# A change to a kernel

A Trainium2 kernel in raw Bass. Each change is traced through the code before it is run; then its result is given, and at the end why.

## The inputs

From the reference program:

~~~python
D_MODEL = 1024
BATCH = 1
SEQ = 256
DEPTH = 2
HEAD_DIM = 64
FOX_HEADS = 8
SB_HEADS = 8
DIFF_HEADS = 4
DIFF_VDIM = 2 * HEAD_DIM
FOX_WIDTH = FOX_HEADS * HEAD_DIM
SB_WIDTH = SB_HEADS * HEAD_DIM
DIFF_QK_WIDTH = DIFF_HEADS * 2 * HEAD_DIM
DIFF_V_WIDTH = DIFF_HEADS * DIFF_VDIM
BRANCH_WIDTH = 512
N_BRANCHES = 3
Q_BLOCK = 128
FFN_DIM = 3584
N_EXPERTS = 8
TOP_K = 2
RMS_EPS = 1e-6
ALIBI_MAX_BIAS = 8.0
N_DENSE = (DEPTH + 1) // 2
N_MOE = DEPTH // 2
SPLIT_SIZES = (FOX_WIDTH, FOX_WIDTH, FOX_WIDTH, FOX_HEADS,
               SB_WIDTH, SB_WIDTH, SB_WIDTH,
               DIFF_QK_WIDTH, DIFF_QK_WIDTH, DIFF_V_WIDTH,
               N_BRANCHES * D_MODEL)
IN_DIM = sum(SPLIT_SIZES)
kernel_name = 'hybrid_fox_stickbreak_diffattn_moe_block'
_drawn_inputs = setup_inputs
def setup_inputs(seed: int = 0) -> dict:
    key = jax.random.key(seed)
    ks = jax.random.split(key, 20)
    f32 = jnp.float32
    def nrm(k, shape, s):
        return jax.random.normal(k, shape, f32) * s
    return {
        'x': nrm(ks[0], (BATCH, SEQ, D_MODEL), 1.0),
        'c': nrm(ks[1], (BATCH, D_MODEL), 1.0),
        'w_ada': nrm(ks[2], (DEPTH, 2, D_MODEL, 3 * D_MODEL), D_MODEL ** -0.5),
        'b_ada': nrm(ks[3], (DEPTH, 2, 3 * D_MODEL), 0.01),
        'norm_g': 1.0 + nrm(ks[4], (DEPTH, 4, D_MODEL), 0.02),
        'w_in': nrm(ks[5], (DEPTH, D_MODEL, IN_DIM), D_MODEL ** -0.5),
        'fox_f_bias': 2.0 + nrm(ks[6], (DEPTH, FOX_HEADS), 0.5),
        'diff_lambda': nrm(ks[7], (DEPTH, 4, HEAD_DIM), 0.1),
        'diff_subln_g': 1.0 + nrm(ks[8], (DEPTH, DIFF_VDIM), 0.02),
        'w_branch': nrm(ks[9], (DEPTH, N_BRANCHES, BRANCH_WIDTH, D_MODEL), BRANCH_WIDTH ** -0.5),
        'w_out': nrm(ks[10], (DEPTH, D_MODEL, D_MODEL), D_MODEL ** -0.5),
        'ffn_w_gate': nrm(ks[11], (N_DENSE, D_MODEL, FFN_DIM), D_MODEL ** -0.5),
        'ffn_w_up': nrm(ks[12], (N_DENSE, D_MODEL, FFN_DIM), D_MODEL ** -0.5),
        'ffn_w_down': nrm(ks[13], (N_DENSE, FFN_DIM, D_MODEL), FFN_DIM ** -0.5),
        'moe_router': nrm(ks[14], (N_MOE, D_MODEL, N_EXPERTS), D_MODEL ** -0.5),
        'moe_w_gate': nrm(ks[15], (N_MOE, N_EXPERTS, D_MODEL, FFN_DIM), D_MODEL ** -0.5),
        'moe_w_up': nrm(ks[16], (N_MOE, N_EXPERTS, D_MODEL, FFN_DIM), D_MODEL ** -0.5),
        'moe_w_down': nrm(ks[17], (N_MOE, N_EXPERTS, FFN_DIM, D_MODEL), FFN_DIM ** -0.5),
    }
def setup_inputs(seed=0):
    import zlib
    import numpy as np
    out = dict(_drawn_inputs(seed))
    spreads = {}
    factors = {}
    for name, (base, spread) in spreads.items():
        noise = np.random.default_rng([zlib.crc32(name.encode()), seed]).standard_normal(out[name].shape)
        drawn = base * np.exp(spread * noise) if base else spread * noise
        out[name] = __import__('jax').numpy.asarray(drawn.astype(out[name].dtype))
    for name, factor in factors.items():
        out[name] = (out[name] * factor).astype(out[name].dtype)
    return out
~~~

## The kernel

This version passes the check below. Parts that the changes do not touch are left out, as marked.

~~~python
import math
from contextlib import ExitStack
import concourse.bass as bass
from concourse import mybir
F32 = mybir.dt.float32
F32R = mybir.dt.float32r
I32 = mybir.dt.int32
ACT = mybir.ActivationFunctionType
ALU = mybir.AluOpType
AX = mybir.AxisListType
P = 128
D = 1024
SEQ = 256
TILES = SEQ // P
KC = D // P
HEAD = 64
NE = 8
FFN = 3584
NB = 512
# ... lines 20 to 40 left out
MAX_OVER = 3
# ... lines 42 to 44 left out
FT = 4
# ... lines 46 to 50 left out
SMALL = P // 2
# ... lines 52 to 58 left out
PAIRS = 3
LARGE_RANK = PAIRS + 1
NEXT_LARGE = NE + MAX_OVER + 4
# ... lines 62 to 98 left out
    for pair, at in enumerate(PAIR_AT):
        ev.append((at, "pair", 2 * pair))
    for k, at in enumerate(SCORE_AT):
# ... lines 102 to 133 left out
def build(nc, x, c, w_ada, b_ada, norm_g, w_in, fox_f_bias, diff_lambda, diff_subln_g, w_branch,
# ... lines 135 to 137 left out
    with ctx:
# ... lines 139 to 192 left out
        zero_r = sb("zero_r", [P, NB], F32R)
# ... lines 194 to 259 left out
        by_load = sb("by_load", [P, 5, NE], into=moe_stack)
        compared = sb("compared", [P, NE, NE], into=moe_stack)
        pick_rows = sb("pick_rows", [P, TILES, P], into=moe_stack)
        slots = sb("slots", [P, P], into=moe_stack)
        rt = sb("rt", [P, 20, TILES, NE], into=moe_stack)
        route = sb("route", [P, 2, TILES, NE], into=moe_stack)
        rank = sb("rank", [P, TILES, NE], into=moe_stack)
        index = sb("index", [P, NE], into=moe_stack)
        rs = sb("rs", [P, 16, TILES], into=moe_stack)
        row_f = sb("row_f", [P, 2, TILES], into=moe_stack)
        row_i = sb("row_i", [P, 2, TILES], I32, into=moe_stack)
# ... lines 271 to 273 left out
        expert_f = sb("expert_f", [P, 20], into=moe_stack)
        expert_i = sb("expert_i", [P, 20], I32, into=moe_stack)
# ... lines 276 to 282 left out
        BLANK = ([(slot_rows, b) for b in range(1, NE + MAX_OVER)]
# ... lines 284 to 334 left out
        row_ready, xT_filled = sem("row_ready"), sem("xT_filled")
# ... lines 336 to 339 left out
        count_read, xg_modulated = sem("count_read"), sem("xg_modulated")
        full_by_act, full_by_dve = sem("full_by_act"), sem("full_by_dve")
        count_done, passes_ready, moeconst_ready = sem("count_done"), sem("passes_ready"), sem("moeconst_ready")
# ... lines 343 to 351 left out
        MIX_AT = [0, MIX_UNITS + PASS_UNITS]
# ... lines 353 to 487 left out
        def _(sp):
# ... lines 489 to 493 left out
            def load_piece(p, s, part, c0):
# ... lines 495 to 497 left out
                row = w[c0] if isinstance(c0, int) else w[bass.ds(c0, 1)].rearrange("o p n -> p (o n)")
# ... lines 499 to 510 left out
            def load_start(half, k):
                rows = ada_rows(0)[k][:, 0:2 * D].rearrange("p (a n) -> p a n", a=2)
                sp.dma_start(ada_start[:, k, :, half_cols(half)], rows[:, :, half_cols(half)]
                             ).then_inc(start_landed[half * KC + k], 16)
            def mixer(layer):
                p = 0
                for i in range(MIX_UNITS):
# ... lines 518 to 542 left out
                    if layer == 0 and i >= 16 and i % 4 == 0 and i // 4 - 4 < len(BLANK):
                        rows, b = BLANK[i // 4 - 4]
# ... lines 545 to 547 left out
            def ffn(u0, w_gate, w_up, w_down):
# ... lines 549 to 551 left out
                def down(at, step, f):
                    rows = w_down.rearrange("(f r) n -> f r n", r=NB)
                    rows = rows[f] if isinstance(f, int) else rows[bass.ds(f, 1)].rearrange("o r n -> (o r) n")
                    for k in range(4):
                        load_unit((u0 + at + k, step), chunks(rows)[
                            :, UC * (k % 2):UC * (k % 2 + 1), NB * (k // 2):NB * (k // 2 + 1)])
# ... lines 558 to 580 left out
            def block_of(rows, b):
                rows = rows.rearrange("(b p) n -> b p n", p=P)
# ... lines 583 to 594 left out
            def load_rows_small(rows):
                sp.dma_start(xrow_s[0:SMALL], block_of(slot_rows, rows)[0:SMALL]).then_inc(xrow_landed, 16)
            def load_rows_large(rows):
                sp.dma_start(xrow[:], block_of(slot_rows, rows)).then_inc(xrow_landed, 16)
            def store_large(pas, rows):
                sp.wait_ge(out_copied, pass_no(pas))
                sp.wait_ge(rows_zeroed, 16 * len(BLANK))
                sp.dma_start(block_of(out_rows, rows), e_out[:]).then_inc(out_stored, 16)
            def store_small(pas, rows):
                sp.wait_ge(small_copied, 2 * pass_no(pas))
                sp.dma_start(block_of(out_rows, rows), e_out_s[:]).then_inc(out_stored, 16)
            def moe(pas, e, rows=None, begun=0):
                first = pas is FIRST_PASS
                for i in range(begun, MOE_UNITS):
# ... lines 609 to 613 left out
                    if first and i == 20:
                        sp.sem_inc(out_free, 1)
                    if first and i == 25:
                        sp.wait_ge(rows_spread, 64)
                        load_rows_small(LARGE_RANK + 1)
                        load_rows_large(1)
                    if not first and i == 12:
                        store_large(pas, rows[0])
                    if not first and i == 14:
                        store_small(pas, rows[1])
                    if not first and i == 20:
                        sp.wait_ge(out_stored, pass_no(pas) * 32)
                        sp.sem_inc(out_free, 1)
            def joint(pas, e_small, e_large, last_small, last_large, next_small, next_large):
                no = pass_no(pas)
                for i, (who, kind, b, k) in enumerate(JOINT_LIST):
# ... lines 630 to 642 left out
                    if i == 30:
                        sp.wait_ge(out_stored, no * 32)
                        sp.sem_inc(out_free, 1)
# ... lines 646 to 666 left out
            def expert_at(r):
                return sp.value_load(expert_i[0:1, r:r + 1], min_val=0, max_val=NE - 1)
            def block_at(r, top=NE + MAX_OVER - 1):
                return sp.value_load(expert_i[0:1, r:r + 1], min_val=0, max_val=top)
            moe(FIRST_PASS, 0, begun=MOE_RAW // 2)
            sp.wait_ge(passes_ready, 1)
            dummy = NE + MAX_OVER
            for p in range(1, PAIRS + 1):
                joint((p, -1), expert_at(LARGE_RANK + p), expert_at(p), LARGE_RANK + p - 1 if p > 1 else dummy, p - 1,
                      LARGE_RANK + p + 1 if p < PAIRS else 1, p + 1 if p < PAIRS else block_at(NEXT_LARGE))
            final = sp.value_load(expert_i[0:1, NE + MAX_OVER:NE + MAX_OVER + 1], min_val=PAIRS + 1,
                                  max_val=PAIRS + 1 + MAX_OVER)
            for j in range(MAX_OVER):
                with sp.If(final > PAIRS + 1 + j):
                    joint((PAIRS + 1 + j, -1), 0, expert_at(NE + j), dummy if j else LARGE_RANK + PAIRS,
                          NE + j - 1 if j else PAIRS, 1, block_at(NEXT_LARGE + 1 + j))
            before_last = block_at(NE + MAX_OVER + 1)
            before_small = block_at(NE + MAX_OVER + 3, NE + MAX_OVER)
            pairs = sp.value_load(expert_i[0:1, NE + MAX_OVER + 2:NE + MAX_OVER + 3], min_val=PAIRS,
                                  max_val=PAIRS + MAX_OVER)
            moe((pairs, 1), expert_at(LARGE_RANK), (before_last, before_small))
# ... lines 688 to 692 left out
        def _(pool):
# ... lines 694 to 699 left out
            own(nc.gpsimd.affine_select(out=ident[:], in_=ident[:], compare_op=ALU.not_equal, fill=1.0,
                                        base=0, pattern=[[-1, P]], channel_multiplier=1))
            own(nc.gpsimd.affine_select(out=tri[:], in_=ones[:], compare_op=ALU.is_ge, fill=0.0,
                                        base=0, pattern=[[1, P]], channel_multiplier=-1))
            nc.gpsimd.affine_select(out=tri_strict[:], in_=ones[:], compare_op=ALU.is_gt, fill=0.0,
                                    base=0, pattern=[[1, P]], channel_multiplier=-1).then_inc(consts_ready, 1)
            for layer in range(2):
# ... lines 707 to 713 left out
                own(nc.gpsimd.affine_select(out=key_rows[:], in_=key_rows[:], compare_op=ALU.is_ge, fill=0.0,
                                            base=-16, pattern=[[0, 1]], channel_multiplier=1))
                own(nc.gpsimd.affine_select(out=key_rows[:], in_=key_rows[:], compare_op=ALU.is_ge, fill=0.0,
                                            base=31, pattern=[[0, 1]], channel_multiplier=-1))
# ... lines 718 to 721 left out
                for mask, op in ((fox_mask[:, 0:P], ALU.is_ge), (fox_mask[:, 2 * P:3 * P], ALU.is_ge),
                                 (maskf[:], ALU.is_gt)):
                    own(nc.gpsimd.affine_select(out=mask, in_=zeros[:, 0:P], compare_op=op,
                                                fill=MASKED, base=0, pattern=[[-1, P]], channel_multiplier=1))
                for b in range(TILES):
                    at = distf[:, b * P:(2 * b + 1) * P]
                    own(nc.gpsimd.iota(at, pattern=[[1, (b + 1) * P]], base=-b * P, channel_multiplier=-1,
                                       allow_small_or_imprecise_dtypes=True))
                    own(nc.gpsimd.affine_select(out=at, in_=at, compare_op=ALU.is_ge, fill=MASKED, base=b * P,
# ... lines 731 to 737 left out
            pool.wait_ge(y_squared, 12)
            own(nc.gpsimd.memset(route[:], 0.0))
            own(nc.gpsimd.iota(slots[:], pattern=[[1, P]], base=0, channel_multiplier=0,
                               allow_small_or_imprecise_dtypes=True))
            own(nc.gpsimd.iota(rank[:], pattern=[[0, TILES], [-1, NE]], base=NE, channel_multiplier=0,
                               allow_small_or_imprecise_dtypes=True))
            own(nc.gpsimd.iota(index[:], pattern=[[1, NE]], base=0, channel_multiplier=0,
                               allow_small_or_imprecise_dtypes=True))
# ... lines 746 to 753 stand in the diff
            for t in range(TILES):
# ... lines 755 to 760 stand in the diff
                    nc.gpsimd.indirect_dma_start(out=y_rows[:, q, t], out_offset=None, in_=out_rows,
                                                 in_offset=row_at(q, t)).then_inc(back_landed[t], 16)
        @block.tensor
        def _(pe):
            mm = nc.tensor.matmul
            def unit(u, banks, stationary, c0, opens, closes, between=None):
                whi, wlo = w_slot(u)
                pe.wait_ge(lo_ready, place(u) + 1)
# ... lines 769 to 938 left out
            def mixer(layer):
# ... lines 940 to 1026 left out
                def products(n, chunk, banks, opens=False):
                    for b in (1, 0):
                        keys = (b + 1) * P
                        for half in range(2):
                            rows = slice(half * HEAD, (half + 1) * HEAD)
# ... lines 1032 to 1147 left out
            def ffn(u0):
# ... lines 1149 to 1157 left out
                def down(at, step):
                    for c in range(HALF):
                        for k in range(2):
                            unit((u0 + at + 2 * c + k, step), downs[c], act_sta, UC * k, False, False)
# ... lines 1162 to 1199 left out
            def group(pas, kind, f, units=range(4)):
                banks = {"g": [4] if f == FT - 1 else [4, 5], "u": [5] if f == FT - 1 else [6, 7], "d": [0, 1]}[kind]
                hi_rows, lo_rows = (eT_hi_end, eT_lo_end) if f == FT - 1 else (eT_hi, eT_lo)
                total = 2 if f == FT - 1 else 4
# ... lines 1204 to 1224 left out
            def moe(pas, last_one=False):
# ... lines 1226 to 1245 left out
                for f in (1, 2):
# ... lines 1247 to 1252 left out
                    if f == 1:
                        if first:
                            pe.wait_ge(count_read, 1)
# ... lines 1256 to 1282 left out
            def joint(pas):
                no = pass_no(pas)
                def units(who, kind, b, which=range(4)):
                    base = {"L": 4, "S": 6}[who]
# ... lines 1287 to 1466 left out
            pe.wait_ge(passes_ready, 1)
# ... lines 1468 to 1476 left out
        def _(act):
# ... lines 1478 to 1564 left out
            def last_close():
                for t in range(TILES):
                    for b in range(HALF):
# ... lines 1568 to 1570 left out
                        act.sem_inc(block_squared, 1)
# ... lines 1572 to 1579 left out
            def first_norm(half):
                scaled = scale_ready if half else first_scaled
                b = 2 * half
                act.wait_ge(scaled, 1)
# ... lines 1584 to 1589 left out
                act.wait_ge(scaled, 2)
# ... lines 1591 to 1605 left out
            def mixer(layer):
                heads0, uses0 = NH * layer, NT * layer
                base = MIX_AT[layer]
                def job_wait(j):
                    act.wait_ge(unit_used, base + JOB_END[layer][j] + 1)
# ... lines 1611 to 1722 left out
                def splits(at, step, k):
                    for i in range(k):
                        split((u0 + at + i, step))
# ... lines 1726 to 1746 left out
            def moe(pas, last_one=False):
                first, no = pas is FIRST_PASS, pass_no(pas)
                def splits(lo, hi):
                    moe_splits(pas, lo, hi)
# ... lines 1751 to 1785 left out
                if last_one:
                    act.wait_ge(out_free, no + 1)
                    act.sem_inc(rows_final, 1)
# ... lines 1789 to 1822 left out
            def gathered_small_high(no):
                act.wait_ge(xg_s_half, 2 * no + 1)
                go(xg_s[:, :, 0:SMALL], full_s[:], ACT.Copy).then_inc(xg_s_half, 1)
# ... lines 1826 to 1988 left out
            act.wait_ge(passes_ready, 1)
# ... lines 1990 to 2000 left out
        def _(dve):
            own = Own(dve, dve_own)
            tt, ts, stt = nc.vector.tensor_tensor, nc.vector.tensor_scalar, nc.vector.scalar_tensor_tensor
            copy = nc.vector.tensor_copy
            reduce = nc.vector.tensor_reduce
            def split(u):
                dve.wait_ge(hi_ready, place(u) + 1)
                whi, wlo = w_slot(u)
                tt(wlo, raw_slot(u)[1], whi.bitcast(F32), ALU.subtract).then_inc(lo_ready, 1)
# ... lines 2010 to 2014 left out
            def piece(p, s, part, c0, bias=None):
# ... lines 2016 to 2018 left out
                total = ada_sum[:, region(s, part)]
# ... lines 2020 to 2025 left out
                if bias is not None:
                    dve.wait_ge(ada_used, p[0] + 1)
                    dve.sem_inc(bias_used, 1)
# ... lines 2029 to 2033 left out
            def scale(s, i):
                dve.wait_ge(mod_summed, 2 * s + i + 1)
                sums = ps[:, sums_bank(s, i), i * KC:(i + 1) * KC]
                if i == 0:
                    stt(mod_col[:, 0], sums, 1.0, g_col[:, :, s], ALU.add, ALU.mult).then_inc(scale_ready, 1)
                else:
                    copy(mod_col[:, 1], sums).then_inc(scale_ready, 1)
# ... lines 2041 to 2044 left out
            def add_rows(s, t):
                dve.wait_ge(y_scaled, 4 * s + 2 * t + 2)
                dve.wait_ge(rstd_ready, rows_left(s, t) + 1)
                stt(xs[:, t], h[:, t], stat[:, 8 + t:9 + t], xs[:, t], ALU.mult, ALU.add).then_inc(x_ready, 1)
            def diagonal(s, t):
                dve.wait_ge(rstd_ready, rows_left(s - 1, t) + 2 if s else t + 1)
                ts(diag[:, t], ident[:], stat[:, 14 + t:15 + t], None, ALU.mult).then_inc(diag_ready, 1)
            def fill_pair(s, t, b):
# ... lines 2053 to 2059 left out
                dve.sem_inc(full_by_dve, 1)
            def low_pair(s, t, b):
                dve.wait_ge(hT_half, pairs_left(s, t) + b + 1)
                tt(by_tile(hT_lo, UC * b, UC)[:, t], xg_full[:, UC * b:UC * b + UC],
                   by_tile(hT_hi, UC * b, UC)[:, t].bitcast(F32), ALU.subtract).then_inc(hT_ready, 1)
# ... lines 2065 to 2074 left out
            def raw_low(t, half):
                dve.wait_ge(hT_half, raw_left(t, half) + 1)
                tt(by_tile(hT_lo, 4 * half, 4)[:, t], raw_x(t, half), by_tile(hT_hi, 4 * half, 4)[:, t].bitcast(F32),
                   ALU.subtract).then_inc(hT_ready, 1)
# ... lines 2079 to 2114 left out
            def last_close():
                dve.wait_ge(gate_ready, 4)
                def scaled(t, b):
                    cols = slice(b * NB, (b + 1) * NB)
                    own(tt(h[:, t, cols], ps[:, 4 + 2 * t + b], mod_gate[:, cols], ALU.mult))
                for t in range(TILES):
# ... lines 2121 to 2124 left out
                    stt(xs[:, t], h[:, t], stat[:, 8 + t:9 + t], xs[:, t], ALU.mult, ALU.add).then_inc(x_ready, 1)
            def start_sums(half, k):
# ... lines 2127 to 2130 left out
                for i, (part, row) in enumerate(((1, g_post), (0, ada_bias))):
                    if k:
                        dve.wait_ge(start_used, 2 * (half * SUMMED[0] + k - 1) + i + 1)
                    stt(ada_sum[:, part, cols], ada_start[:, k, part, cols], c_silu[:, k:k + 1],
                        ada_sum[:, part, cols] if k else row[:, cols], ALU.mult, ALU.add).then_inc(start_used, 1)
# ... lines 2136 to 2144 left out
            def first_norm(half):
# ... lines 2146 to 2149 left out
                dve.sem_inc(full_by_dve, 1)
                for b in (2 * half, 2 * half + 1):
# ... lines 2152 to 2154 left out
                    tt(hT_lo[:, UC * b:UC * b + UC], full[:, b % 2], hT_hi[:, UC * b:UC * b + UC].bitcast(F32),
                       ALU.subtract).then_inc(hT_ready, 1)
            def modulated(out, rows, k):
                return ts(out, rows, mod_col[:, 0, k:k + 1], mod_col[:, 1, k:k + 1], ALU.mult, ALU.add)
            def mixer(layer):
                heads0, uses0 = NH * layer, NT * layer
                base = MIX_AT[layer]
                def event(e):
# ... lines 2163 to 2167 left out
                    elif what == "ffback":
                        dve.wait_ge(t_filled, uses0 + T_AT[e[1:]] + 1)
                        tt(fgate[:, 0], psT[:, 0:16].rearrange("p (t n) -> p t n", t=TILES),
                           f_bias[:].unsqueeze(1).to_broadcast([P, TILES, 8]), ALU.add).then_inc(fpre_ready, 1)
                        dve.wait_ge(fpre_ready, layer + 1)
                        dve.sem_inc(t_read, 1)
                    elif what == "lam":
# ... lines 2175 to 2179 left out
                        stt(fgate[:, 3], fgate[:, 0], 0.0, fgate[:, 2], ALU.min, ALU.subtract).then_inc(logf_ready, 1)
                    elif what == "cum":
# ... lines 2182 to 2187 left out
                        dve.sem_inc(cumrows_ready, 1)
                        dve.sem_inc(t_read, 1)
# ... lines 2190 to 2194 left out
                    elif what == "scores":
                        k = e[2]
                        branch = HEADS[k][0]
                        if branch == SB:
# ... lines 2199 to 2206 left out
                            tt(soft[:, k % 2], z, tail[:], ALU.subtract).then_inc(loga_ready, 1)
# ... lines 2208 to 2247 left out
                    elif what == "values" and HEADS[e[2]][0] == DIFF:
# ... lines 2249 to 2252 left out
                        copy(diff_rows[:, :, hd * P:(hd + 1) * P], src).then_inc(o_ready, 1)
                    elif what == "values" and e[2] % 2:
                        n, hd = HEADS[e[2]]
                        dve.wait_ge(o_half, 8 * layer + (e[2] + 1) // 2)
                        tt(oT_lo[:, n, hd // 2], turned_values(e[2]), oT_hi[:, n, hd // 2].bitcast(F32), ALU.subtract
                           ).then_inc(o_ready, 2)
                    elif what == "diffnorm":
                        dve.wait_ge(o_ready, heads0 + NH)
                        own(tt(values_in[:, 1], diff_rows, diff_rows, ALU.mult))
                        reduce(dstat[:, 0], values_in[:, 1].rearrange("p t (n k) -> p (t n) k", k=P), AX.X, ALU.add
                               ).then_inc(dsum_ready, 1)
                    elif what == "diffscale":
                        dve.wait_ge(drstd_ready, layer + 1)
                        o = diff_rows.rearrange("p t (n k) -> p (t n) k", k=P)
                        own(tt(o, o, dstat[:, 1].unsqueeze(2).to_broadcast([P, 8, P]), ALU.mult))
                        tt(o, o, subln[:].unsqueeze(1).to_broadcast([P, 8, P]), ALU.mult).then_inc(dscaled, 1)
                    elif what == "oT":
                        dve.wait_ge(t_half, 2 * layer + e[2] + 1)
                        tt(by_tile(oT_lo[:, 0], 0, 4)[:, e[2]], psT.rearrange("p (c k) -> p c k", k=P),
                           by_tile(oT_hi[:, 0], 0, 4)[:, e[2]].bitcast(F32), ALU.subtract).then_inc(t_read, 1)
                    elif what == "merge":
# ... lines 2274 to 2276 left out
                        dve.wait_ge(unit_used, base + JOB_END[layer][j] + 1)
# ... lines 2278 to 2290 left out
                    elif what == "mergedT":
                        half = e[2]
                        dve.wait_ge(mT_half, 2 * layer + half + 1)
                        for t in range(TILES):
                            last = tt(by_tile(hT_lo, 4 * half, 4)[:, t],
                                      ps[:, 4 + 2 * half + t].rearrange("p (c k) -> p c k", k=P),
                                      by_tile(hT_hi, 4 * half, 4)[:, t].bitcast(F32), ALU.subtract)
                        last.then_inc(mT_ready, 1)
                limit = base + MIX_UNITS
                p = 0
                for i in range(MIX_UNITS):
                    split_to(min(base + i + 1 + AHEAD, limit))
# ... lines 2303 to 2310 left out
            def ffn(u0):
                ups = ps[:, 6:8]
                def splits(at, step, k):
                    for i in range(k):
                        split((u0 + at + i, step))
# ... lines 2316 to 2319 left out
                def turned(f):
                    dve.wait_ge(aT_half, f + 1)
                    for t in range(TILES):
                        last = tt(by_tile(aT_lo, 0, 4)[:, t], ups[:, t].rearrange("p (c k) -> p c k", k=P),
                                  by_tile(aT_hi, 0, 4)[:, t].bitcast(F32), ALU.subtract)
# ... lines 2325 to 2331 left out
                with dve.Fori(1, FB) as f:
# ... lines 2333 to 2335 left out
                    copy(c_cur[:], c_silu[:, bass.ds(f, 1)]).then_inc(ccur_ready, 1)
# ... lines 2337 to 2347 left out
            def moe_split(i, pas):
                whi, wlo = moe_w(i, pas)
                dve.wait_ge(hi_ready, moe_place(i, pas) + 1)
                tt(wlo, moe_raw(i), whi.bitcast(F32), ALU.subtract).then_inc(lo_ready, 1)
            def gathered_all_low(no):
                dve.wait_ge(xg_half, no + 3)
                tt(xg_lo[:], xg_full, xg_hi[:].bitcast(F32), ALU.subtract).then_inc(xg_ready, 1)
            def moe(pas, last_one=False):
                first = pas is FIRST_PASS
                def splits(lo, hi):
                    for i in range(lo, hi):
                        moe_split(i, pas)
                def add_weighted(t):
                    dve.wait_ge(weighted, t + 1)
                    stt(y_rows[:, 0, t], y_rows[:, 1, t], rs[:, 8, t:t + 1], y_rows[:, 0, t], ALU.mult, ALU.add
                        ).then_inc(summed, 1)
                def sum_rest(t):
                    dve.wait_ge(sum_hi, t + 1)
                    tt(lo_wide[:, t, WIDE:2 * WIDE], y_rows[:, 0, t], hi_wide[:, t, WIDE:2 * WIDE].bitcast(F32),
                       ALU.subtract).then_inc(sum_lo, 1)
# ... lines 2368 to 2370 left out
                    n, bank = (1, 5) if f == FT - 1 else (2, 6)
                    tt(half_rows(e_act)[:, 0:n], half_rows(e_gate)[:, 0:n], ps[:, bank:bank + n], ALU.mult
                       ).then_inc(act_done, 1)
                def turned(f):
                    dve.wait_ge(aT_half, moe_steps(f, pas) + 1)
                    if f == FT - 1:
                        ins = tt(eT_lo_end.rearrange("p c k -> p (c k)"), ps[:, 5],
                                 eT_hi_end.rearrange("p c k -> p (c k)").bitcast(F32), ALU.subtract)
                    else:
# ... lines 2380 to 2390 stand in the diff
                    product(0)
                splits(11, 13)
                turned(0)
                splits(13, 19)
                product(1)
# ... lines 2396 to 2401 stand in the diff
                splits(31, 36)
                if first:
                    keep_own()
                turned(2)
                splits(36, 39)
                product(3)
                splits(39, 41)
                if last_one:
                    add_weighted(0)
# ... lines 2411 to 2419 left out
            def gathered_small_low(no):
                dve.wait_ge(xg_s_half, 2 * no + 2)
                tt(xg_s[:, :, SMALL:P], full_s[:], xg_s[:, :, 0:SMALL].bitcast(F32), ALU.subtract
                   ).then_inc(xg_s_ready, 1)
            def joint(pas):
# ... lines 2425 to 2435 left out
                def small_low(b):
                    dve.wait_ge(small_hi, small_steps(b, pas) + 1)
                    tile, n = (eT_s, NB) if b else (eT_s_start, NB // 2)
                    tt(tile[:, :, SMALL:P], folded[:, 1, 0:n].rearrange("p (c k) -> p c k", k=SMALL),
                       tile[:, :, 0:SMALL].bitcast(F32), ALU.subtract).then_inc(small_lo, 1)
# ... lines 2441 to 2446 left out
                def turned(b):
                    dve.wait_ge(aT_half, moe_steps(b, pas) + 1)
                    if b:
                        ins = tt(by_chunk(eT_lo), ps[:, 4:6], by_chunk(eT_hi).bitcast(F32), ALU.subtract)
                    else:
                        ins = tt(eT_lo_end.rearrange("p c k -> p (c k)"), ps[:, 0],
                                 eT_hi_end.rearrange("p c k -> p (c k)").bitcast(F32), ALU.subtract)
# ... lines 2454 to 2490 left out
            def pick_first():
                for t in range(TILES):
                    last = ts(pick_rows[:, t], slots[:], route[:, 0, t, 0:1], rs[:, 9, t:t + 1],
                              ALU.is_equal, ALU.mult)
                last.then_inc(rows_picked, 1)
            def pick_own():
                own(ts(row_own[:], row_f[:], float(P * LARGE_RANK), None, ALU.subtract))
                for q, tile in enumerate((pick_rows, diag)):
                    for t in range(TILES):
                        last = ts(tile[:, t], slots[:], row_own[:, q, t:t + 1], rs[:, 7 + q, t:t + 1],
                                  ALU.is_equal, ALU.mult)
                last.then_inc(own_picked, 1)
            def keep_own():
                dve.wait_ge(own_turned, 1)
                reduce(own_weight[:], ps[:, 2, 0:TILES * P], AX.X, ALU.add)
                ts(own_sel[:], ps[:, 2, 0:TILES * P].rearrange("p (t k) -> p t k", t=TILES), 0.0, None, ALU.is_gt
                   ).then_inc(own_kept, 1)
            def routing():
                bc = lambda col: col.unsqueeze(2).to_broadcast([P, TILES, NE])
                both = ps[:, 0:TILES, 0:2 * NE].rearrange("p t (a e) -> p a t e", a=2)
                own(copy(rt[:, 0], both[:, 0]))
                own(tt(rt[:, 0], rt[:, 0], both[:, 1], ALU.add))
                for t in range(TILES):
                    own(stt(rt[:, 0, t], rt[:, 0, t], stat[:, 14 + t:15 + t], ps[:, 0, 2 * NE:3 * NE],
                            ALU.mult, ALU.add))
                for a in range(2):
                    logits, equal, first, hot = rt[:, 5 * a], rt[:, 5 * a + 1], rt[:, 5 * a + 2], rt[:, 5 * a + 3]
                    own(reduce(rs[:, 2 * a], logits, AX.X, ALU.max))
                    own(tt(equal, logits, bc(rs[:, 2 * a]), ALU.is_equal))
                    own(tt(first, equal, rank[:], ALU.mult))
                    own(reduce(rs[:, 2 * a + 1], first, AX.X, ALU.max))
                    own(tt(hot, first, bc(rs[:, 2 * a + 1]), ALU.is_equal))
                    if a == 0:
                        own(stt(rt[:, 5], hot, FAR, logits, ALU.mult, ALU.add))
                tt(rs[:, 4], rs[:, 2], rs[:, 0], ALU.subtract).then_inc(wdiff_ready, 1)
                own(tt(route[:, 1], rt[:, 3], rt[:, 8], ALU.add))
                dve.sem_inc(sel_ready, 1)
                own(tt(rs[:, 9], route[:, 1, :, 0], stat[:, 14:16], ALU.mult))
                first_split(0)
                dve.wait_ge(count_done, 1)
                own(copy(route[:, 0], ps[:, 1, 0:2 * NE].rearrange("p (t e) -> p t e", t=TILES)))
                pick_first()
                first_split(1).then_inc(lo_ready, 1)
            def first_split(half):
# ... lines 2535 to 2538 left out
                return tt(wlo[:, cols], moe_raw(0)[:, cols], whi[:, cols].bitcast(F32), ALU.subtract)
            def gathered_low(half):
                dve.wait_ge(xg_half, half + 1)
                cols = slice(4 * half, 4 * half + 4)
                tt(xg_lo[:, cols], xg_full[:, cols], xg_hi[:, cols].bitcast(F32), ALU.subtract).then_inc(xg_ready, 1)
            def weights_of_choice():
                dve.wait_ge(wexp_ready, 1)
                own(ts(rs[:, 6], rs[:, 5], 1.0, None, ALU.add))
                own(nc.vector.reciprocal(rs[:, 7], rs[:, 6]))
                own(tt(rs[:, 8], rs[:, 5], rs[:, 7], ALU.mult))
# ... lines 2549 to 2606 stand in the diff
                    dve.wait_ge(last_hi, b + 1)
                    stt(w_lo_more[:, 0, cols], ps[:, b], own_weight[:, 0:1], w_hi_more[:, 0, cols].bitcast(F32),
                        ALU.mult, ALU.subtract).then_inc(last_lo, 1)
            own(nc.vector.memset(g_post[:], 0.0))
            own(nc.vector.memset(g_pre[:], 0.0))
            own(nc.vector.memset(zero_r[:].bitcast(F32), 0.0))
            dve.sem_inc(rows_blank, 1)
            dve.wait_ge(c_ready, 1)
            dve.wait_ge(consts_ready, 1)
            for k in range(SUMMED[0]):
                start_sums(0, k)
                if k == 5:
                    dve.wait_ge(g_turned, 1)
                    own(copy(g_col[:], ps[:, 1, 4 * KC:8 * KC].rearrange("p (k a) -> p k a", a=4)))
# ... lines 2621 to 2623 left out
            for k in range(SUMMED[1]):
                split_to(min(k + 2, FIRST_UNITS // 2))
                start_sums(1, k)
                if k == 0:
                    dve.wait_ge(start_used, 2 * SUMMED[0] + 2)
                    dve.sem_inc(bias_used, 2)
# ... lines 2630 to 2643 left out
            dve.wait_ge(xT_filled, 1)
            for k in range(2, 4):
                last = modulated(xg_full[:, k], first_x(k), k)
            last.then_inc(full_by_dve, 1)
            gathered_low(0)
            weights_of_choice()
            moe_split(1, FIRST_PASS)
            gathered_low(1)
            for k in range(2, 6):
                moe_split(k, FIRST_PASS)
            gate(3)
            moe(FIRST_PASS)
            final = dve.value_load(expert_i[0:1, NE + MAX_OVER:NE + MAX_OVER + 1], min_val=PAIRS + 1,
                                  max_val=PAIRS + 1 + MAX_OVER)
            with dve.Fori(1, final) as p:
                joint((p, -1))
            pairs = dve.value_load(expert_i[0:1, NE + MAX_OVER + 2:NE + MAX_OVER + 3], min_val=PAIRS,
                                  max_val=PAIRS + MAX_OVER)
            moe((pairs, 1), True)
            last_result()
            last_close()
_INS = ["x", "c", "w_ada", "b_ada", "norm_g", "w_in", "fox_f_bias", "diff_lambda", "diff_subln_g", "w_branch",
        "w_out", "ffn_w_gate", "ffn_w_up", "ffn_w_down", "moe_router", "moe_w_gate", "moe_w_up", "moe_w_down"]
_OUTS = [((1, SEQ, D), "float32")]
# ... lines 2668 to 2684 left out
~~~

## The check

Each version is built for the chip and then run in the instruction-level simulator with its race detector on. The run must end, and the outputs must be finite and agree with the reference within bounds. A version can fail by a data race, a semaphore race, a deadlock, NaN or inf, wrong values, a read of memory that it has not written, or a refusal by the build. The simulator fills memory that was never written with NaN and refuses most reads of bytes that still belong to an earlier tile.

## Change 1, to the kernel above

~~~diff
--- before.py
+++ after.py
@@ -746,8 +746,78 @@
             own(nc.gpsimd.tensor_tensor(fold[:, 0:SMALL], ident[:, 0:SMALL], ident[:, SMALL:P], ALU.add))
             nc.gpsimd.tensor_tensor(fold[:, SMALL:P], ident[:, 0:SMALL], ident[:, SMALL:P], ALU.add
                                     ).then_inc(moeconst_ready, 1)
+            tt, ts = nc.gpsimd.tensor_tensor, nc.gpsimd.tensor_scalar
+            def sum_of_eight(out, rows):
+                own(tt(rows[:, :, 0:4], rows[:, :, 0:4], rows[:, :, 4:8], ALU.add))
+                own(tt(rows[:, :, 0:2], rows[:, :, 0:2], rows[:, :, 2:4], ALU.add))
+                own(tt(out, rows[:, :, 0], rows[:, :, 1], ALU.add))
+            def order_by_load():
+                counts, load, at_rank, room, small = (by_load[:, n] for n in range(5))
+                over, over_no, scaled = rt[:, 10, 0], rt[:, 11, 0], rt[:, 12, 0]
+                along = lambda row, n=NE: row.unsqueeze(1).to_broadcast([P, n, NE])
+                down = lambda row, n=NE: row.unsqueeze(2).to_broadcast([P, n, NE])
+                own(ts(load, counts, float(NE), None, ALU.mult))
+                own(tt(load, load, index[:], ALU.subtract))
+                own(nc.gpsimd.memset(load[:, 0:1], float(P * P * NE)))
+                own(tt(compared[:], along(load), down(load), ALU.is_gt))
+                sum_of_eight(at_rank, compared)
+                own(ts(small, at_rank, float(LARGE_RANK), None, ALU.is_gt))
+                own(ts(room, small, float(SMALL - P), float(P), ALU.mult, ALU.add))
+                own(tt(over, counts, room, ALU.is_gt))
+                own(tt(compared[:], along(index[:]), down(index[:]), ALU.is_le))
+                own(tt(compared[:], compared[:], along(over), ALU.mult))
+                sum_of_eight(over_no, compared)
+            def rows_of_slots():
+                rows, base, over, jump = rt[:, 4], rt[:, 9, 0], rt[:, 15], rt[:, 16, 0]
+                room = by_load[:, 3]
+                bc = lambda row: row.unsqueeze(1).to_broadcast([P, TILES, NE])
+                own(ts(base, by_load[:, 2], float(P), None, ALU.mult))
+                own(tt(rows, route[:, 0], bc(base), ALU.add))
+                own(tt(over, route[:, 0], bc(room), ALU.is_ge))
+                own(ts(jump, rt[:, 11, 0], float(P), float(P * (NE - 1)), ALU.mult, ALU.add))
+                own(tt(jump, jump, base, ALU.subtract))
+                own(tt(jump, jump, room, ALU.subtract))
+                own(tt(over, over, bc(jump), ALU.mult))
+                own(tt(rows, rows, over, ALU.add))
+                for q in range(2):
+                    own(tt(rt[:, 17 + q], rt[:, 3 + 5 * q], rows, ALU.mult))
+                    sum_of_eight(row_f[:, q], rt[:, 17 + q])
+                nc.gpsimd.tensor_copy(row_i[:], row_f[:]).then_inc(row_ready, 1)
+            def experts_by_rank():
+                at_rank, scaled = by_load[:, 2], rt[:, 12, 0]
+                over, over_no = rt[:, 10, 0], rt[:, 11, 0]
+                along = lambda row, n=NE: row.unsqueeze(1).to_broadcast([P, n, NE])
+                down = lambda row, n=NE: row[:, 0:n].unsqueeze(2).to_broadcast([P, n, NE])
+                own(tt(compared[:], along(at_rank), down(index[:]), ALU.is_equal))
+                own(tt(compared[:], compared[:], along(index[:]), ALU.mult))
+                sum_of_eight(expert_f[:, 0:NE], compared)
+                own(tt(scaled, over, index[:], ALU.mult))
+                own(ts(over, index[:], 1.0, None, ALU.add))
+                third = compared[:, 0:MAX_OVER]
+                own(tt(third, along(over_no, MAX_OVER), down(over, MAX_OVER), ALU.is_equal))
+                own(tt(third, third, along(scaled, MAX_OVER), ALU.mult))
+                sum_of_eight(expert_f[:, NE:NE + MAX_OVER], third)
+                total, at = over_no[:, NE - 1:NE], NE + MAX_OVER
+                own(ts(expert_f[:, at:at + 1], total, float(PAIRS + 1), None, ALU.add))
+                own(ts(expert_f[:, at + 2:at + 3], total, float(PAIRS), None, ALU.add))
+                own(ts(expert_f[:, at + 3:at + 4], total, 0.0, None, ALU.is_gt))
+                own(ts(expert_f[:, at + 1:at + 2], total, float(NE - PAIRS - 1), None, ALU.add))
+                own(tt(expert_f[:, at + 1:at + 2], expert_f[:, at + 1:at + 2], expert_f[:, at + 3:at + 4], ALU.mult))
+                own(ts(expert_f[:, at + 1:at + 2], expert_f[:, at + 1:at + 2], float(PAIRS), None, ALU.add))
+                own(ts(expert_f[:, at + 3:at + 4], expert_f[:, at + 3:at + 4], float(NE + MAX_OVER - LARGE_RANK - PAIRS),
+                       float(LARGE_RANK + PAIRS), ALU.mult, ALU.add))
+                into = expert_f[:, NEXT_LARGE:NEXT_LARGE + MAX_OVER + 1]
+                own(ts(scaled[:, 0:MAX_OVER + 1], index[:, 0:MAX_OVER + 1], float(NE - LARGE_RANK), None, ALU.add))
+                own(ts(into, index[:, 0:MAX_OVER + 1], total, None, ALU.is_lt))
+                own(tt(into, into, scaled[:, 0:MAX_OVER + 1], ALU.mult))
+                own(ts(into, into, float(LARGE_RANK), None, ALU.add))
+                nc.gpsimd.tensor_copy(expert_i[:, 0:NEXT_LARGE + MAX_OVER + 1],
+                                      expert_f[:, 0:NEXT_LARGE + MAX_OVER + 1]).then_inc(passes_ready, 1)
             def row_at(q, t):
                 return bass.IndirectOffsetOnAxis(ap=row_i[:, q, t:t + 1], axis=0)
+            pool.wait_ge(count_read, 1)
+            order_by_load()
+            rows_of_slots()
             pool.wait_ge(rows_zeroed, 16 * len(BLANK))
             pool.wait_ge(xhat_ready, 2)
             pool.wait_ge(row_ready, 1)
@@ -755,6 +825,7 @@
                 for q in range(2):
                     nc.gpsimd.indirect_dma_start(out=slot_rows, out_offset=row_at(q, t), in_=h[:, t], in_offset=None
                                                  ).then_inc(rows_spread, 16)
+            experts_by_rank()
             pool.wait_ge(rows_final, 1)
             for t in range(TILES):
                 for q in range(2):
@@ -2380,11 +2451,8 @@
                         ins = tt(by_chunk(eT_lo), ps[:, 6:8], by_chunk(eT_hi).bitcast(F32), ALU.subtract)
                     ins.then_inc(aT_ready, 1)
                 if first:
-                    splits(6, 8)
-                    order_by_load()
-                    splits(8, 11)
+                    splits(6, 11)
                     product(0)
-                    rows_of_slots()
                 else:
                     gathered_all_low(pass_no(pas) - 1)
                     splits(0, 11)
@@ -2396,6 +2464,7 @@
                 splits(19, 25)
                 turned(1)
                 if first:
+                    dve.wait_ge(row_ready, 1)
                     pick_own()
                 splits(25, 31)
                 product(2)
@@ -2549,58 +2618,6 @@
                 dve.wait_ge(count_done, 2)
                 own(copy(by_load[:, 0], ps[:, 0, 3 * NE:4 * NE]))
                 dve.sem_inc(count_read, 1)
-            def order_by_load():
-                counts, load, at_rank, room, small = (by_load[:, n] for n in range(5))
-                over, over_no = rt[:, 10, 0], rt[:, 11, 0]
-                along = lambda row: row.unsqueeze(1).to_broadcast([P, NE, NE])
-                down = lambda row: row.unsqueeze(2).to_broadcast([P, NE, NE])
-                own(stt(load, counts, float(NE), index[:], ALU.mult, ALU.subtract))
-                own(nc.vector.memset(load[:, 0:1], float(P * P * NE)))
-                own(tt(compared[:], along(load), down(load), ALU.is_gt))
-                own(reduce(at_rank, compared[:], AX.X, ALU.add))
-                own(ts(small, at_rank, float(LARGE_RANK), None, ALU.is_gt))
-                own(ts(room, small, float(SMALL - P), float(P), ALU.mult, ALU.add))
-                own(tt(over, counts, room, ALU.is_gt))
-                own(nc.vector.tensor_tensor_scan(over_no, over, zero_r[:, 0:NE].bitcast(F32), 0.0, ALU.add, ALU.add))
-                own(tt(compared[:], along(at_rank), down(index[:]), ALU.is_equal))
-                own(tt(compared[:], compared[:], along(index[:]), ALU.mult))
-                own(reduce(expert_f[:, 0:NE], compared[:], AX.X, ALU.add))
-                for j in range(MAX_OVER):
-                    own(stt(rt[:, 12 + j, 0], over_no, float(j + 1), over, ALU.is_equal, ALU.mult))
-                    own(tt(rt[:, 12 + j, 1], rt[:, 12 + j, 0], index[:], ALU.mult))
-                    own(reduce(expert_f[:, NE + j:NE + j + 1], rt[:, 12 + j, 1], AX.X, ALU.add))
-                total, at = over_no[:, NE - 1:NE], NE + MAX_OVER
-                own(ts(expert_f[:, at:at + 1], total, float(PAIRS + 1), None, ALU.add))
-                own(ts(expert_f[:, at + 2:at + 3], total, float(PAIRS), None, ALU.add))
-                own(ts(expert_f[:, at + 3:at + 4], total, 0.0, None, ALU.is_gt))
-                own(ts(expert_f[:, at + 1:at + 2], total, float(NE - PAIRS - 1), None, ALU.add))
-                own(tt(expert_f[:, at + 1:at + 2], expert_f[:, at + 1:at + 2], expert_f[:, at + 3:at + 4], ALU.mult))
-                own(ts(expert_f[:, at + 1:at + 2], expert_f[:, at + 1:at + 2], float(PAIRS), None, ALU.add))
-                own(ts(expert_f[:, at + 3:at + 4], expert_f[:, at + 3:at + 4], float(NE + MAX_OVER - LARGE_RANK - PAIRS),
-                       float(LARGE_RANK + PAIRS), ALU.mult, ALU.add))
-                into = expert_f[:, NEXT_LARGE:NEXT_LARGE + MAX_OVER + 1]
-                own(ts(rt[:, 12, 0, 0:MAX_OVER + 1], index[:, 0:MAX_OVER + 1], float(NE - LARGE_RANK), None, ALU.add))
-                own(ts(into, index[:, 0:MAX_OVER + 1], total, None, ALU.is_lt))
-                own(tt(into, into, rt[:, 12, 0, 0:MAX_OVER + 1], ALU.mult))
-                own(ts(into, into, float(LARGE_RANK), None, ALU.add))
-                own(copy(expert_i[:, 0:NEXT_LARGE + MAX_OVER + 1], expert_f[:, 0:NEXT_LARGE + MAX_OVER + 1]))
-                dve.sem_inc(passes_ready, 1)
-            def rows_of_slots():
-                rows, base, over, jump = rt[:, 4], rt[:, 9, 0], rt[:, 15], rt[:, 16, 0]
-                room = by_load[:, 3]
-                bc = lambda row: row.unsqueeze(1).to_broadcast([P, TILES, NE])
-                own(ts(base, by_load[:, 2], float(P), None, ALU.mult))
-                own(tt(rows, route[:, 0], bc(base), ALU.add))
-                own(tt(over, route[:, 0], bc(room), ALU.is_ge))
-                own(stt(jump, rt[:, 11, 0], float(P), base, ALU.mult, ALU.subtract))
-                own(tt(jump, jump, room, ALU.subtract))
-                own(ts(jump, jump, float(P * (NE - 1)), None, ALU.add))
-                own(tt(over, over, bc(jump), ALU.mult))
-                own(tt(rows, rows, over, ALU.add))
-                for q in range(2):
-                    own(tt(rt[:, 17 + q], rt[:, 3 + 5 * q], rows, ALU.mult))
-                    own(reduce(row_f[:, q], rt[:, 17 + q], AX.X, ALU.add))
-                copy(row_i[:], row_f[:]).then_inc(row_ready, 1)
             def last_result():
                 for b in range(HALF):
                     cols = slice(WIDE + b * NB, WIDE + (b + 1) * NB)
~~~

### Trace

1. The diff in order.
   - Hunk 1 adds `tt, ts`, `sum_of_eight`, `order_by_load`, `rows_of_slots` and `experts_by_rank` on GpSimd. They write `by_load`, `compared`, `rt[4, 9..12, 15..18]`, `row_f`, `row_i`, `expert_f` and `expert_i`, and increment `row_ready` and `passes_ready`. It also adds `pool.wait_ge(count_read, 1)` and the first two calls.
   - Hunk 2 calls `experts_by_rank()` after the four scatters.
   - Hunk 3 drops both calls from the Vector first pass and merges `splits(6, 8)` and `splits(8, 11)` into `splits(6, 11)`.
   - Hunk 4 adds `dve.wait_ge(row_ready, 1)` before `pick_own()`.
   - Hunk 5 deletes the Vector definitions, including the `own(copy(expert_i...))` and the Vector increments of both semaphores.

2. Inputs of the moved block. GpSimd reads `by_load[:, 0]`, `route[:, 0]`, `rt[:, 3]`, `rt[:, 8]` and `index`. Vector writes the first with `own(copy(by_load[:, 0], ...))` and then does `dve.sem_inc(count_read, 1)`. `route[:, 0]`, `rt[:, 3]` and `rt[:, 8]` are `own` writes earlier in `routing()`. `index` is GpSimd's own iota. The body of `Own` is not printed; its uses pair each result with a wait before the next step. `pool.wait_ge(count_read, 1)` therefore orders these inputs. For these inputs PSUM is still read only by Vector, so the Trainium skill's rule that GpSimd cannot access PSUM is kept.

3. Is GpSimd safe against itself? The Trainium skill's GPSIMD reference says consecutive Pool instructions are no barrier between cores when partitions owned by another core are read. All operands here stay in their partitions, and each step is wrapped in `own` besides. The last `tensor_copy` of `rows_of_slots` and of `experts_by_rank` carries its increment itself. That closes the internal chain.

4. Does `sum_of_eight` equal the reduce? For `compared` it adds columns 4:8 onto 0:4, then 2:4 onto 0:2, then 0 and 1. Input and output start at the same element, so the in-place form is elementwise. The shapes are [P,8,4], [P,8,2] and [P,8], with TILES=2 or MAX_OVER=3 in the middle for the other callers. The values are small integers or one-hot products, so the order of addition changes nothing.

5. Values of `order_by_load`. `load` = counts*8 - index, as before. `compared[i][j]` = load[j] > load[i], so `at_rank` agrees. For the scan, `index[j] <= index[i]` times `over[j]`, summed over j, is the inclusive prefix sum. For i=0 it is over[0], for i=3 it is over[0..3], and for i=7 it is the total. Same result, and `zero_r` is no longer needed here.

6. Values of `rows_of_slots`. `jump` = 128*over_no + 896 - base - room. The old form was 128*over_no - base - room + 896, which is equal and exact in fp32. `row_f[:, q]` is [P,2]. The `row_i` copy increments `row_ready` to 1, and the pool's later `wait_ge(row_ready, 1)` precedes the indirect DMAs.

7. Values of `experts_by_rank`. `scaled` = over*index is taken before `over` is overwritten with index+1. Then `third[i][j]` = (over_no[j] == i+1)*over[j]*index[j] for i = 0, 1, 2, matching the old loop. `scaled` is reused only after `third` has consumed it. The columns written are 0..7, 8..10, 11, 12, 13, 14 and 15..18. The integer copy reads 0:19, and all of it is written, inside the 20 columns.

8. Does the split leave a clobber? `experts_by_rank` overwrites `rt[:, 10, 0]`, `rt[:, 12, 0]` and `compared`, after `rows_of_slots` on the same engine. The scatters read `row_i` and `h`, which it does not touch. On Vector, printed later code uses `rs`, `row_f`, `slots` and `route`, with no `rt` read after `routing()`.

9. Hunk 4. `pick_own` reads `row_f`, now written by GpSimd. `row_ready` fires after the copy that follows the `own` writes of `row_f`, so `dve.wait_ge(row_ready, 1)` covers it. Can it deadlock? GpSimd reaches that copy needing only `count_read`, which Vector has already incremented, so there is no cycle. SP's `wait_ge(rows_spread, 64)` at i=25 needs the scatters, whose printed waits precede that work.

10. Readers of `expert_i`. SP has `sp.wait_ge(passes_ready, 1)` before its `value_load`s. TensorE and ScalarE have `pe.wait_ge(passes_ready, 1)` and `act.wait_ge(passes_ready, 1)`. Vector has `moe(FIRST_PASS)` followed directly by `final = dve.value_load(expert_i[0:1, NE + MAX_OVER:...])`. Before the change Vector wrote `expert_i` itself with `own(copy(expert_i...))`, whose own wait ordered the copy, so it needed no wait on `passes_ready`. That writer has moved to GpSimd, and the diff adds no wait on `passes_ready` for Vector.

11. Does another chain order it? `row_ready` is incremented before the scatters and before `experts_by_rank`, so it says nothing about `expert_i`. `own_turned`, `aT_half`, `hi_ready` and `weighted` come from TensorE and ScalarE. SP passes its `passes_ready` wait only after issuing the first pass's units, so first-pass `hi_ready` values do not need it. The scatters' increments to `rows_spread` are issued before the expert table is computed. GpSimd's next printed action is a wait on `rows_final`, which comes from the last pass. Lines 2411 to 2419, the tail of Vector's `moe`, are left out, as are the bodies around the TensorE and ScalarE waits. Nothing printed there carries the order.

12. Consequence. GpSimd writes `expert_i[:, 0:19]` while Vector's sequencer reads `expert_i[0:1, 11:12]` and later 13. In time, Vector has dozens of splits to run first, so the loaded value is probably right. The Trainium skill's architecture page says engines run in parallel and synchronize only through semaphores, so elapsed time is no order.

13. Weighing. The arithmetic, the coverage of columns, the operand memories and `row_ready` all close. The one open place is Vector's `value_load` of `expert_i` after its writer moved to GpSimd, with no wait on `passes_ready`. It is absent on every schedule, so a detector that works by ordering should report a write and a read of the same SBUF bytes before any wrong value shows. The forecast is a data race. The remaining doubt is an order hidden in the left-out tail, or a detector that does not count register loads.

Verdict before the run: it fails with a data race (chance of passing: 20 in 100).

### Result

The version was refused by the build.

~~~text
AssertionError: tensor_tensor on nc.gpsimd: is_gt with in0 dt.float32, in1 dt.float32 and out dt.float32 has no Pool-engine datapath: with a floating-point out the Pool engine runs only pow, or add, subtract and mult on floating-point inputs (neuron-cc: NCC_IBIR766 "the Pool engine only supports pow/add/subtract/mult for float TensorTensor", or NCC_IXCG966 / NCC_IXCG083 when in0 is a 32- or 64-bit integer); use nc.vector.tensor_tensor
  line 2699, in kernel: build(nc, *args)
  line 692, in build: @block.gpsimd
  line 819, in _: order_by_load()
  line 762, in order_by_load: own(tt(compared[:], along(load), down(load), ALU.is_gt))
~~~

## Trying a fix

The build refuses `tt(compared[:], along(load), down(load), ALU.is_gt)` at line 762, reached from line 819: a Pool `tensor_tensor` with a floating-point out takes only pow, or add, subtract and mult. Change 1 moved this float32 comparison from Vector by adding `order_by_load` on GpSimd. Five more tensor comparisons stand behind it: `counts` with `room`, `index` with `index`, `route[:, 0]` with `room`, `at_rank` with `index`, and `over_no` with `over`. A repair needs the same ones and zeros on GpSimd. Subtracting and then comparing with 0.0 through `tensor_scalar` supplies them, exactly for these small integers, and keeps the move. Separately, as steps 10 to 13 found, Vector loads `expert_i` without waiting for its new writer, so it needs a `passes_ready` wait.

~~~diff
--- before.py
+++ after.py
@@ -760,10 +760,13 @@
                 own(tt(load, load, index[:], ALU.subtract))
                 own(nc.gpsimd.memset(load[:, 0:1], float(P * P * NE)))
-                own(tt(compared[:], along(load), down(load), ALU.is_gt))
+                own(tt(compared[:], along(load), down(load), ALU.subtract))
+                own(ts(compared[:], compared[:], 0.0, None, ALU.is_gt))
                 sum_of_eight(at_rank, compared)
                 own(ts(small, at_rank, float(LARGE_RANK), None, ALU.is_gt))
                 own(ts(room, small, float(SMALL - P), float(P), ALU.mult, ALU.add))
-                own(tt(over, counts, room, ALU.is_gt))
-                own(tt(compared[:], along(index[:]), down(index[:]), ALU.is_le))
+                own(tt(over, counts, room, ALU.subtract))
+                own(ts(over, over, 0.0, None, ALU.is_gt))
+                own(tt(compared[:], along(index[:]), down(index[:]), ALU.subtract))
+                own(ts(compared[:], compared[:], 0.0, None, ALU.is_le))
                 own(tt(compared[:], compared[:], along(over), ALU.mult))
                 sum_of_eight(over_no, compared)
@@ -774,5 +777,6 @@
                 own(ts(base, by_load[:, 2], float(P), None, ALU.mult))
                 own(tt(rows, route[:, 0], bc(base), ALU.add))
-                own(tt(over, route[:, 0], bc(room), ALU.is_ge))
+                own(tt(over, route[:, 0], bc(room), ALU.subtract))
+                own(ts(over, over, 0.0, None, ALU.is_ge))
                 own(ts(jump, rt[:, 11, 0], float(P), float(P * (NE - 1)), ALU.mult, ALU.add))
                 own(tt(jump, jump, base, ALU.subtract))
@@ -789,5 +793,6 @@
                 along = lambda row, n=NE: row.unsqueeze(1).to_broadcast([P, n, NE])
                 down = lambda row, n=NE: row[:, 0:n].unsqueeze(2).to_broadcast([P, n, NE])
-                own(tt(compared[:], along(at_rank), down(index[:]), ALU.is_equal))
+                own(tt(compared[:], along(at_rank), down(index[:]), ALU.subtract))
+                own(ts(compared[:], compared[:], 0.0, None, ALU.is_equal))
                 own(tt(compared[:], compared[:], along(index[:]), ALU.mult))
                 sum_of_eight(expert_f[:, 0:NE], compared)
@@ -795,5 +800,6 @@
                 own(ts(over, index[:], 1.0, None, ALU.add))
                 third = compared[:, 0:MAX_OVER]
-                own(tt(third, along(over_no, MAX_OVER), down(over, MAX_OVER), ALU.is_equal))
+                own(tt(third, along(over_no, MAX_OVER), down(over, MAX_OVER), ALU.subtract))
+                own(ts(third, third, 0.0, None, ALU.is_equal))
                 own(tt(third, third, along(scaled, MAX_OVER), ALU.mult))
                 sum_of_eight(expert_f[:, NE:NE + MAX_OVER], third)
@@ -2671,4 +2677,5 @@
             gate(3)
             moe(FIRST_PASS)
+            dve.wait_ge(passes_ready, 1)
             final = dve.value_load(expert_i[0:1, NE + MAX_OVER:NE + MAX_OVER + 1], min_val=PAIRS + 1,
                                   max_val=PAIRS + 1 + MAX_OVER)
~~~

Every GpSimd `tensor_tensor` printed in the moved block is now add, subtract or mult, and each difference is an exact integer whose sign gives the old mask. The Vector wait orders both table loads and closes no cycle, since `passes_ready` needs nothing from Vector after its first pass. The main risk is a Pool restriction on comparing through `tensor_scalar`, or a buffer reuse in left-out lines; both look less likely than a pass. Chance of passing: 79 in 100.

The patched version passed the check.

The run confirms that the build accepts the six subtractions, each with its comparison against 0.0, and that the values and the order pass; the patched version was not run on a chip. The patch cures the fault and keeps the whole move. It costs six extra GpSimd instructions and makes Vector wait for the expert table before its pair loop. No run tested that wait alone, so its need rests on the printed code; lines 2411 to 2419, the tail of Vector's `moe`, are left out.

## Why change 1 failed

What decides the case is a limit on operation and dtype together, known from the build's message: a Pool `tensor_tensor` with a floating-point output has only a few arithmetic operations, and comparisons are not among them. Before the change four of these six comparisons stood as `tensor_tensor` on `nc.vector`. `tensor_scalar` on GpSimd does take `is_gt`, `is_ge`, `is_le` and `is_equal`, as the passing run shows. The largest value, `float(P * P * NE)` = 131072, keeps the differences exact in fp32.

For the second fault the rule is that a reader needs a semaphore order after its writer, by its own wait or by a chain of others, once the writer is on another engine; before the change the wait in Vector's `own(copy(expert_i...))` had ordered the two, so none on `passes_ready` was needed.

On a chip. The build refuses this version, so no program exists and nothing reaches a chip.

The trace in hindsight. Step 13 went wrong, and steps 5 and 7 are true of the values but left out the check that decides. Step 2 is true, but of the limits of the engine it checked only that Pool operands stay out of PSUM. Step 4 is true of the additions. Step 5 took `compared[i][j]` = load[j] > load[i] as computed, and step 7 did the same with the equality in `third`; both checked values, not whether GpSimd has that operation for two float tensors. Step 6 did not mention the `is_ge` in `rows_of_slots`. Step 13 then closed "the operand memories" with no word on operations, and wrongly called the `value_load` the one open place, so its forecast of a data race missed the refusal.

The hint was in the diff: the same `tt(..., ALU.is_gt)` stood under `nc.vector`, and the printed older GpSimd code uses `tensor_tensor` only with `ALU.add`, leaving comparisons to `affine_select`. That is a reason to question the six lines; the rule itself is known only from the message.

The second fault, in steps 10 and 11, stands on the printed lines unless a left-out one carries the order, and the patched version closes it with `dve.wait_ge(passes_ready, 1)`. Whether the race detector would have reported the version without that wait is not run. Even so, a build refusal comes before any race.

To carry over. When elementwise work moves from Vector to GpSimd, check each `tensor_tensor` for operation and dtype together: by this message a float output allows only pow, or add, subtract and mult on float inputs. Do this before tracing order, and also look for readers on the old engine that relied on the moved writer's own wait.
